# Start-up of the trunk: order of the Pool constants, the tensor engine's waits on them, and the first weight conversion on the scalar engine

A Trainium2 kernel in raw Bass, reviewed for correctness before it was run.

## The reference

~~~python
import math
import jax, jax.numpy as jnp
from jax import lax
import numpy as np
D_MODEL = 1024
BATCH = 1
SEQ = 512
DEPTH = 2
DEC_BATCH = 8
DEC_SEQ = 16
PAST_LEN = 1024
CHUNK = 64
N_HEADS = 16
HEAD_DIM = D_MODEL // N_HEADS
SB_BLOCK = 128
POOL_WINDOWS = (2, 4, 8, 16)
N_POOL_GROUPS = len(POOL_WINDOWS)
POOL_GROUP = D_MODEL // N_POOL_GROUPS
POOL_MAX = max(POOL_WINDOWS)
D_FF = ((8 * D_MODEL // 3 + 255) // 256) * 256
PLE_DIM = 256
N_POOL = (DEPTH + 1) // 2
N_SB = DEPTH // 2
ALPHA = (2.0 * DEPTH) ** 0.25
BETA = (8.0 * DEPTH) ** -0.25
LN_EPS = 1e-5
SB_SCALE = 1.0 / math.sqrt(HEAD_DIM)
kernel_name = "streaming_pool_stickbreak_hybrid"
def layer_norm(x, g, b):
    xf = x.astype(jnp.float32)
    mu = jnp.mean(xf, axis=-1, keepdims=True)
    var = jnp.mean(jnp.square(xf - mu), axis=-1, keepdims=True)
    y = (xf - mu) * lax.rsqrt(var + LN_EPS)
    return (y * g.astype(jnp.float32) + b.astype(jnp.float32)).astype(x.dtype)
def swiglu(x, w1, w3, w2):
    return (jax.nn.silu(x @ w1) * (x @ w3)) @ w2
def pool_mixer(x, prev, pos0, w_grp, scale):
    B, S, D = x.shape
    xe = jnp.concatenate([prev.astype(x.dtype), x], axis=1)
    cs = lax.cumsum(xe.astype(jnp.float32), axis=1)
    cs = jnp.concatenate([jnp.zeros((B, 1, D), jnp.float32), cs], axis=1)
    end = cs[:, POOL_MAX:]
    pos = pos0 + jnp.arange(S)
    outs = []
    for g, w in enumerate(POOL_WINDOWS):
        sl = slice(g * POOL_GROUP, (g + 1) * POOL_GROUP)
        start = cs[:, POOL_MAX - w:POOL_MAX - w + S, sl]
        cnt = jnp.minimum(w, pos + 1).astype(jnp.float32)
        mean = (end[..., sl] - start) / cnt[None, :, None]
        outs.append(mean - x[..., sl].astype(jnp.float32))
    y = jnp.stack(outs, axis=2).astype(x.dtype)
    y = jnp.einsum('bsgc,gcd->bsgd', y, w_grp).reshape(B, S, D) * scale
    new_prev = xe[:, -(POOL_MAX - 1):]
    return y, new_prev
def sb_core(q, k, v, q_pos, k_pos):
    z = jnp.einsum('bqhd,bkhd->bhqk', q, k, preferred_element_type=jnp.float32) * SB_SCALE
    mask = k_pos[None, :] < q_pos[:, None]
    log_keep = jnp.where(mask, jax.nn.log_sigmoid(-z), 0.0)
    after = lax.cumsum(log_keep, axis=3, reverse=True) - log_keep
    w = jnp.where(mask, jnp.exp(jax.nn.log_sigmoid(z) + after), 0.0)
    return jnp.einsum('bhqk,bkhd->bqhd', w.astype(v.dtype), v)
def sb_qkv(x, w_in):
    B, S, _ = x.shape
    qkv = (x @ w_in).reshape(B, S, 3, N_HEADS, HEAD_DIM)
    return qkv[:, :, 0], qkv[:, :, 1], qkv[:, :, 2]
def sb_prompt(x, w_in, w_out):
    B, S, D = x.shape
    q, k, v = sb_qkv(x, w_in)
    nblk = S // SB_BLOCK
    qb = q.reshape(B, nblk, SB_BLOCK, N_HEADS, HEAD_DIM).transpose(1, 0, 2, 3, 4)
    pb = jnp.arange(S).reshape(nblk, SB_BLOCK)
    kpos = jnp.arange(S)
    o = lax.map(lambda a: sb_core(a[0], k, v, a[1], kpos), (qb, pb))
    o = o.transpose(1, 0, 2, 3, 4).reshape(B, S, D)
    return o @ w_out, k, v
def sb_sample(x, k_cache, v_cache, w_in, w_out):
    B, S, D = x.shape
    q, k, v = sb_qkv(x, w_in)
    k_all = jnp.concatenate([k_cache.astype(k.dtype), k], axis=1)
    v_all = jnp.concatenate([v_cache.astype(v.dtype), v], axis=1)
    past = k_cache.shape[1]
    q_pos = past + jnp.arange(S)
    k_pos = jnp.arange(past + S)
    o = sb_core(q, k_all, v_all, q_pos, k_pos).reshape(B, S, D)
    return o @ w_out, k, v
def setup_inputs(seed: int = 0) -> dict:
    key = jax.random.key(seed)
    ks = jax.random.split(key, 20)
    nrm = jax.random.normal
    f32 = jnp.float32
    return {
        "x_prompt": nrm(ks[0], (BATCH, SEQ, D_MODEL), f32),
        "x_sample": nrm(ks[1], (DEC_BATCH, DEC_SEQ, D_MODEL), f32),
        "cache_k": nrm(ks[2], (N_SB, DEC_BATCH, PAST_LEN, N_HEADS, HEAD_DIM), f32),
        "cache_v": nrm(ks[3], (N_SB, DEC_BATCH, PAST_LEN, N_HEADS, HEAD_DIM), f32),
        "state_pool": nrm(ks[4], (N_POOL, DEC_BATCH, POOL_MAX - 1, D_MODEL), f32),
        "p_prompt": nrm(ks[5], (DEPTH, BATCH, SEQ, PLE_DIM), f32),
        "p_sample": nrm(ks[6], (DEPTH, DEC_BATCH, DEC_SEQ, PLE_DIM), f32),
        "ln_g": 1.0 + 0.02 * nrm(ks[7], (DEPTH, 4, D_MODEL), f32),
        "ln_b": 0.02 * nrm(ks[8], (DEPTH, 4, D_MODEL), f32),
        "ffn_w1": nrm(ks[9], (DEPTH, 2, D_MODEL, D_FF), f32) * D_MODEL ** -0.5,
        "ffn_w3": nrm(ks[10], (DEPTH, 2, D_MODEL, D_FF), f32) * D_MODEL ** -0.5,
        "ffn_w2": nrm(ks[11], (DEPTH, 2, D_FF, D_MODEL), f32) * (D_FF ** -0.5 * BETA),
        "pool_w": nrm(ks[12], (N_POOL, N_POOL_GROUPS, POOL_GROUP, POOL_GROUP), f32) * (POOL_GROUP ** -0.5 * BETA),
        "pool_scale": 1.0 + 0.02 * nrm(ks[13], (N_POOL, D_MODEL), f32),
        "sb_w_in": nrm(ks[14], (N_SB, D_MODEL, 3 * D_MODEL), f32) * D_MODEL ** -0.5,
        "sb_w_out": nrm(ks[15], (N_SB, D_MODEL, D_MODEL), f32) * (D_MODEL ** -0.5 * BETA),
        "ple_w_gate": nrm(ks[16], (DEPTH, D_MODEL, D_MODEL), f32) * D_MODEL ** -0.5,
        "ple_b_gate": 0.02 * nrm(ks[17], (DEPTH, D_MODEL), f32),
        "ple_w_proj": nrm(ks[18], (DEPTH, PLE_DIM, D_MODEL), f32) * (PLE_DIM ** -0.5 * BETA),
    }
def reference(x_prompt, x_sample, cache_k, cache_v, state_pool, p_prompt, p_sample,
              ln_g, ln_b, ffn_w1, ffn_w3, ffn_w2, pool_w, pool_scale,
              sb_w_in, sb_w_out, ple_w_gate, ple_b_gate, ple_w_proj):
    def half_ffn(x, i, n):
        h = 0.5 * swiglu(x, ffn_w1[i, n], ffn_w3[i, n], ffn_w2[i, n])
        return layer_norm(ALPHA * x + h, ln_g[i, 2 * n], ln_b[i, 2 * n])
    def post_mixer(x, m, p_i, i):
        x = layer_norm(ALPHA * x + m, ln_g[i, 1], ln_b[i, 1])
        x = half_ffn(x, i, 1)
        gate = jax.nn.sigmoid(x @ ple_w_gate[i] + ple_b_gate[i])
        e = p_i @ ple_w_proj[i]
        return layer_norm(ALPHA * x + gate * e, ln_g[i, 3], ln_b[i, 3])
    xp, xs = x_prompt, x_sample
    kp_l, vp_l, ks_l, vs_l, pp_l, ps_l = [], [], [], [], [], []
    for i in range(DEPTH):
        xp = half_ffn(xp, i, 0)
        xs = half_ffn(xs, i, 0)
        j = i // 2
        if i % 2 == 0:
            prev0 = jnp.zeros((xp.shape[0], POOL_MAX - 1, D_MODEL), xp.dtype)
            mp, np_ = pool_mixer(xp, prev0, 0, pool_w[j], pool_scale[j])
            ms, ns_ = pool_mixer(xs, state_pool[j], state_pool.shape[2] * 0 + PAST_LEN, pool_w[j], pool_scale[j])
            pp_l.append(np_)
            ps_l.append(ns_)
        else:
            mp, kp, vp = sb_prompt(xp, sb_w_in[j], sb_w_out[j])
            ms, kn, vn = sb_sample(xs, cache_k[j], cache_v[j], sb_w_in[j], sb_w_out[j])
            kp_l.append(kp); vp_l.append(vp); ks_l.append(kn); vs_l.append(vn)
        xp = post_mixer(xp, mp, p_prompt[i], i)
        xs = post_mixer(xs, ms, p_sample[i], i)
    new_k_prompt = jnp.stack(kp_l)
    new_v_prompt = jnp.stack(vp_l)
    new_k_sample = jnp.stack(ks_l)
    new_v_sample = jnp.stack(vs_l)
    new_pool_prompt = jnp.stack(pp_l)
    new_pool_sample = jnp.stack(ps_l)
    return (xp, xs, new_k_prompt, new_v_prompt, new_k_sample, new_v_sample, new_pool_prompt, new_pool_sample)
_drawn_inputs = setup_inputs
def setup_inputs(seed=0):
    import zlib
    import numpy as np
    out = dict(_drawn_inputs(seed))
    spreads = {}
    factors = {'pool_scale': 23.673, 'ple_b_gate': 27.28}
    for name, (base, spread) in spreads.items():
        noise = np.random.default_rng([zlib.crc32(name.encode()), seed]).standard_normal(out[name].shape)
        drawn = base * np.exp(spread * noise) if base else spread * noise
        out[name] = __import__('jax').numpy.asarray(drawn.astype(out[name].dtype))
    for name, factor in factors.items():
        out[name] = (out[name] * factor).astype(out[name].dtype)
    return out
~~~

## The kernel before

This version passed the check below.

Parts that the change does not touch are left out, as marked.

~~~python
from contextlib import ExitStack
import concourse.bass as bass
from concourse import mybir
P = 128
D_MODEL = 1024
SEQ = 512
DEPTH = 2
DEC_BATCH = 8
DEC_SEQ = 16
PAST = 1024
HEADS = 16
HEAD_DIM = D_MODEL // HEADS
WINDOWS = (2, 4, 8, 16)
PREV = max(WINDOWS) - 1
D_FF = 2816
PLE = 256
ALPHA = (2.0 * DEPTH) ** 0.25
EPS = 1e-5
SCALE = HEAD_DIM ** -0.5
MASKED = -(2.0 ** 99)
TOKENS = SEQ + DEC_BATCH * DEC_SEQ
TILES = TOKENS // P
PROMPT_TILES = SEQ // P
DC = D_MODEL // P
FC = D_FF // P
FH = FC // 2
PAIRS = HEADS // 2
# ... lines 28 to 30 left out
SIGN = -(1 << 31)
ALU = mybir.AluOpType
ACT = mybir.ActivationFunctionType
CUT = 3 * P
PART = (slice(0, CUT), slice(CUT, TOKENS))
RING = 7
RAWS = 3
DH = D_MODEL // 2
UNITS = [("p", 0, 0), ("p", 1, 0), ("s", 0), ("p", 0, 1), ("p", 1, 1), ("s", 1), ("p", 0, 2), ("p", 1, 2), ("s", 2),
         ("s", 3)]
NU = len(UNITS)
SAMPLE_AT = [u for u, unit in enumerate(UNITS) if unit[0] == "s"]
TWO_HEADS_AT = [u for u, unit in enumerate(UNITS) if unit[0] == "p" and unit[1] == 0]
PART_AT = (384, 896, 0)
PART_COLS = (512, 384, 512)
SB = 4
QK_SLOTS = 2
CAUSAL = [unit for unit in UNITS if unit[0] == "p"]
STEP_EVENTS = {
# ... lines 50 to 60 left out
OF_NEXT = ("qA", "qB", "kA", "kB", "kt4", "kt1")
ON_ACT = ("qA", "qB", "kA", "kB", "kt4")
# ... lines 63 to 151 left out
def streaming_trunk(nc, x_prompt, x_sample, cache_k, cache_v, state_pool, p_prompt, p_sample, ln_g, ln_b, ffn_w1,
# ... lines 153 to 163 left out
    with ExitStack() as ctx:
        def sb(name, shape, dt=F32):
            return ctx.enter_context(nc.sbuf_tensor(name, shape, dt))
        def sem(name):
            return ctx.enter_context(nc.semaphore(name))
        x = sb("x", [P, TILES, D_MODEL])
        act = sb("act", [P, TOKENS])
        ident = sb("ident", [P, P])
        ident_r = sb("ident_r", [P, P], F32R)
        neg_tri = sb("neg_tri", [P, P], F32R)
# ... lines 174 to 183 left out
        at = {k: ctx.enter_context(nc.sbuf_tensor("region_" + k, [P, n // 4], F32)) for k, n in sizes.items()}
        used = dict.fromkeys(sizes, 0)
        def place(where, name, shape, dt=F32, start=None):
# ... lines 187 to 191 left out
            assert used[where] <= sizes[where], (name, used[where], sizes[where])
            base = nc.lookup_mls(at[where].name).memorylocations[0].addr
            return nc.alloc_sbuf_tensor_at(name, shape, dt, offset=base + start)
        xt_hi = place("xt", "xt_hi", [P, DC, TOKENS], F32R)
        xt_lo = place("xt", "xt_lo", [P, DC, TOKENS], F32R)
# ... lines 197 to 238 left out
        ps = ctx.enter_context(nc.psum_tensor("ps", [P, 8, 512], F32))
        const_step = sem("const_step")
        const_r = sem("const_r")
        x_loaded = [sem(f"x_loaded{t}") for t in range(TILES)]
        w_loaded = [sem(f"w_loaded{s}") for s in range(RAWS)]
# ... lines 244 to 424 left out
        def attend(pe, split_of, feature_major, out_early):
# ... lines 426 to 439 left out
            def keys_to_tokens(i, key):
# ... lines 441 to 443 left out
                for t in range(PROMPT_TILES) if key[0] == "kt4" else (PROMPT_TILES,):
                    ins = pe.transpose(ps[:, bank, (t % 4) * P:(t % 4 + 1) * P], k_t[i % 2][:, t * P:(t + 1) * P], ident[:])
                ins.then_inc(aux_full, 1)
            def cached_keys(i, key):
# ... lines 448 to 451 left out
                for kb in range(SB):
                    ins = pe.transpose(ps[:, bank, kb * P:(kb + 1) * P], k_raw[:, sample % 2, j, kb, :], ident[:])
                ins.then_inc(aux_full, 1)
            def own_totals(i, key):
# ... lines 456 to 462 left out
            def transpose_past(i, key):
                pe.wait_ge(past_saved, i + 1)
                bank = event_bank((i, key))
                for g in range(2):
                    ins = pe.transpose(ps[:, bank, g * P:(1 + g) * P], o_past[:, g, :], ident[:])
                ins.then_inc(aux_full, 1)
            def scores(i, u):
# ... lines 470 to 500 left out
            def suffix(i, u):
# ... lines 502 to 515 left out
                else:
                    su = UNITS[u][1]
                    pe.wait_ge(w_rows_done, 4 * i + su + 1)
                    for kb in range(SB):
                        ins = pe.transpose(z[:, kb * P:(kb + 1) * P], relu_s[:, su % 2, kb * P:(kb + 1) * P], ident[:])
                ins.then_inc(s_full, 1)
            def values(i, u):
# ... lines 523 to 696 left out
        def _(pool):
            step = [0]
            def link(ins):
                step[0] += 1
                ins.then_inc(const_step, 1)
                pool.wait_ge(const_step, step[0])
            def load_gb(st):
                for dst, src in zip(gains(st), (ln_g, ln_b)):
                    row = src[st.layer, st.ln:st.ln + 1, :]
                    pool.dma_start(dst[:, :], row.broadcast_to([P, D_MODEL])).then_inc(rows_loaded(st)[0], 16)
            def load_p(layer):
                pool.dma_start(p_tok[:, 0:PROMPT_TILES, :],
                               p_prompt[layer, 0].rearrange("(t p) d -> p t d", p=P)).then_inc(p_loaded, 16)
                pool.dma_start(p_tok[:, PROMPT_TILES, :],
                               p_sample[layer].rearrange("b s d -> (b s) d")).then_inc(p_loaded, 16)
            def build_bands():
                nw = len(WINDOWS)
                steps = [0]
                def link(ins):
                    steps[0] += 1
                    ins.then_inc(band_step, 1)
                    pool.wait_ge(band_step, steps[0])
                def keep(view, base, pattern, slope):
                    return pool.affine_select(out=view, in_=view, compare_op=ALU.is_ge, fill=0.0, base=base,
                                              pattern=pattern, channel_multiplier=slope)
                for k, w in enumerate(WINDOWS):
                    pool.memset(band[:, k], 1.0 / w)
                    pool.memset(band_prev[:, k], 1.0 / w)
                    ins = pool.memset(band_state[:, k], 1.0 / w)
                link(ins)
                for t in range(PREV):
                    k = next(k for k, w in enumerate(WINDOWS) if w > t + 1)
                    ins = pool.memset(band[:, k:, 0, t:t + 1], 1.0 / (t + 1))
                link(ins)
                for k, w in enumerate(WINDOWS):
                    keep(band[:, k], 0, [[0, 3], [1, P]], -1)
                    keep(band_prev[:, k], w - 1 - P, [[-1, PREV + 1]], 1)
                    ins = keep(band_state[:, k], w - 1 - PREV, [[-PREV, DEC_BATCH], [-1, DEC_SEQ]], 1)
                link(ins)
                for k, w in enumerate(WINDOWS):
                    keep(band[:, k], w - 1, [[0, 3], [-1, P]], 1)
                    ins = keep(band_state[:, k], PREV - 1, [[PREV, DEC_BATCH], [0, DEC_SEQ]], -1)
                link(ins)
                for k in range(nw):
                    ins = keep(band[:, k, 2], 0, [[-DEC_SEQ, DEC_BATCH], [0, DEC_SEQ]], 1)
                link(ins)
                for k in range(nw):
                    for kind in range(3):
                        ins = pool.tensor_tensor(band[:, k, kind], band[:, k, kind], ident[:], ALU.subtract)
                link(ins)
            norms = [st for st in stages if st.ln is not None]
            pool.memset(ident[:], 0.0)
            pool.memset(tri_f[:], -1.0)
            pool.memset(ones_f[:], -1.0)
            pool.memset(eps[:], EPS)
            pool.memset(one[:], 1.0)
            link(pool.memset(mask_f[:], 0.0))
            link(pool.affine_select(out=ident[:], in_=ident[:], compare_op=ALU.not_equal, fill=1.0, base=0,
                                    pattern=[[-1, P]], channel_multiplier=1))
            link(pool.affine_select(out=tri_f[:], in_=tri_f[:], compare_op=ALU.is_ge, fill=0.0, base=0,
                                    pattern=[[-1, P]], channel_multiplier=1))
            link(pool.affine_select(out=mask_f[:], in_=mask_f[:], compare_op=ALU.is_gt, fill=MASKED, base=0,
                                    pattern=[[0, 3], [1, P]], channel_multiplier=-1))
            own = mask_f[:, 0, :].rearrange("p (b s) -> p b s", s=DEC_SEQ)
            link(pool.affine_select(out=own, in_=own, compare_op=ALU.is_ge, fill=MASKED, base=0,
                                    pattern=[[-DEC_SEQ, DEC_BATCH], [0, DEC_SEQ]], channel_multiplier=1))
            build_bands()
            pool.wait_ge(w_hi_done, 4)
            load_gb(norms[0])
            for st in stages:
                if st.kind == "pool":
                    pool.wait_ge(acc_full, st.y0)
                    pool.dma_start(state_t[:, :], state_pool[0].rearrange("b r d -> (b r) d")).then_inc(state_loaded, 16)
                    load_gb(st)
                    window = st.prev
                    pool.wait_ge(x_norm, window.norm0 + PROMPT_TILES)
                    pool.dma_start(new_pool_prompt[0, 0], x[P - PREV:P, PROMPT_TILES - 1, :]).then_inc(rows_stored, 16)
                    pool.wait_ge(x_norm, window.norm0 + TILES)
                    for n in range(DEC_BATCH):
                        lo = (n + 1) * DEC_SEQ - PREV
                        pool.dma_start(new_pool_sample[0, n], x[lo:lo + PREV, PROMPT_TILES, :]).then_inc(pool_stored, 16)
                    load_gb(norms[2])
                    pool.wait_ge(piece_full, window.piece_at(TILES - 1))
                    load_p(0)
                if st.kind == "embed":
                    pool.wait_ge(acc_full, st.y0)
                    pool.dma_start(gate_bias[:, :], ple_b_gate[st.layer:st.layer + 1, :].broadcast_to([P, D_MODEL])
                                   ).then_inc(bias_loaded, 16)
                    pool.wait_ge(x_norm, st.norm0)
                    load_gb(st)
                    if st.layer == 0:
                        pool.wait_ge(x_norm, st.norm0 + TILES)
                        load_gb(norms[4])
                if st.kind == "v":
                    pool.wait_ge(acc_full, st.y0)
                    pool.memset(q_blk0[:], 0.0).then_inc(q_blk_zero, 1)
                    pool.memset(q_blk1[:], 0.0).then_inc(q_blk_zero, 1)
                    for n in range(2 * TILES):
                        dh, t = divmod(n, TILES)
                        dst = v_out[:, t, dh * DH:(dh + 1) * DH] if t < PROMPT_TILES else vs_out[:, dh * DH:(dh + 1) * DH]
                        pool.wait_ge(v_done, n + 1)
                        pool.dma_start(dst.rearrange("p (c f) -> p c f", f=P), v_tok[:, 4 * dh:4 * dh + 4, t, :]
                                       ).then_inc(v_stored, 16)
                if st.kind == "attention":
                    def split_o(c):
                        if c == 0:
# ... lines 803 to 842 left out
        def _(se):
# ... lines 844 to 865 left out
            def deviation(st, t):
                se.wait_ge(stat_done, st.norm0 + t + 1)
                se.activation(std[:, t:t + 1], mv[:, t, 1:2], ACT.Sqrt, bias=eps[:, 0:1]).then_inc(std_done, 1)
            def hi(st, t):
                if st.then == "none":
                    return
# ... lines 872 to 980 left out
                    sample_rows(i, 2)
                    exp_ln(g + 4)
                    softplus_hi(i, 3)
                    if follows:
                        evacuate_event((i + 1, ("qB",)))
                    softplus_hi(i, 4)
                    weights(g + 2)
                    weights(g + 3)
                    exp_ln(g + 5)
                    turned(i, 2, 0)
                    sample_rows(i, 5)
                    turned(i, 2, 1)
                    exp_ln(g + 6)
                    weights(g + 4)
                    exp_ln(g + 7)
                    softplus_hi(i, 6)
                    if follows:
                        cvt_to(first_qk + 2 * i + 5)
                    softplus_hi(i, 7)
                    if follows:
                        evacuate_event((i + 1, ("kA",)))
                    weights(g + 5)
                    turned(i, 3, 0)
                    exp_ln(g + 8)
                    weights(g + 6)
                    if follows:
                        evacuate_event((i + 1, ("kB",)))
                    turned(i, 3, 1)
                    sample_rows(i, 8)
                    weights(g + 7)
                    if follows:
                        turned(i + 1, 0, 0)
                    exp_ln(g + 9)
                    if last:
                        cvt_to(first_out + 3)
                    if follows:
                        evacuate_event((i + 1, ("kt4",)))
                weights(NU * PAIRS - 2)
                cvt_to(first_out + 4)
                save_prompt(PAIRS - 1)
                sample_rows(PAIRS - 1, 9)
                weights(NU * PAIRS - 1)
                save_samples(PAIRS - 1)
                split_o(PAIRS - 1)
            for st in stages:
                prev = st.prev
                if st.kind == "load":
                    for t in range(3):
                        hi(st, t)
                    cvt_to(4)
                if st.kind == "gu":
                    if st.head:
                        se.preload_act_table(ACT.Silu)
                    last_of = {}
                    for n, (p, i) in enumerate(st.order(), st.part0 + 1):
                        se.wait_ge(gate_full, n)
                        if p in last_of:
                            se.wait_ge(h_lo_done, last_of[p])
                        last_of[p] = n
                        se.activation(act[:, PART[p]], ps[:, 2 * ((n - 1) % 2), 0:PART[p].stop - PART[p].start],
                                      ACT.Silu).then_inc(act_done, 1)
                        first = st.head and n == st.part0 + 1
                        if first:
                            hi(prev, 3)
                        se.wait_ge(prod_done, n)
                        se.activation(h_hi[:, i, PART[p]], act[:, PART[p]], ACT.Copy).then_inc(h_hi_done, 1)
                        if first:
                            hi(prev, 4)
                            before_attention(st, st.u0 + 5)
                        if st.head and n == st.part0 + 2:
                            before_attention(st, st.u0 + RING)
                        if p == 1:
                            before_attention(st, st.u0 + 2 * i + 2 + RING)
                if st.kind in ("down", "out"):
                    m = st.per_dh
                    if st.kind == "out":
                        cvt_to(st.u0 + RING)
                    before_attention(st, st.u0 + m + RING)
                    if st.ln is None:
                        before_attention(st, st.u0 + 2 * m + RING)
                        continue
                    deviation(st, 0)
                    deviation(st, 1)
                    hi(st, 0)
                    deviation(st, 2)
                    hi(st, 1)
                    deviation(st, 3)
                    before_attention(st, st.u0 + m + RING + 2)
                    hi(st, 2)
                    before_attention(st, st.u0 + m + RING + 3)
                    deviation(st, 4)
                if st.kind == "embed":
                    def sigmoid(n):
                        se.wait_ge(e_bias, st.gate0 + n + 1)
                        se.activation(e_act[:, n % 2, :], e_act[:, n % 2, :], ACT.Sigmoid).then_inc(e_sig, 1)
                    se.preload_act_table(ACT.Sigmoid)
                    sigmoid(0)
                    hi(prev, 3)
                    sigmoid(1)
                    hi(prev, 4)
                    cvt_to(st.u0 + st.per_dh)
                    for c in range(PLE // P):
# ... lines 1083 to 1090 left out
                    for t in range(TILES):
                        if t == 3:
                            hi(st, t - 1)
                        deviation(st, t)
                        if t in (1, 2):
                            hi(st, t - 1)
                        if t < TILES - 1:
                            sigmoid(TILES + t + 1)
# ... lines 1099 to 1101 left out
                if st.kind == "pool":
                    cvt_to(st.u0 + 2 + 4)
                    hi(prev, 3)
                    deviation(st, 0)
                    hi(prev, 4)
                    deviation(st, 1)
                    hi(st, 0)
                    deviation(st, 2)
                    hi(st, 1)
                    hi(st, 2)
                    deviation(st, 3)
                    deviation(st, 4)
                if st.kind == "v":
                    for n in range(2 * TILES):
# ... lines 1116 to 1121 left out
                        if n < 2:
                            hi(prev, 3 + n)
                        if n == 1:
                            cvt_to(st.u0 + RING)
# ... lines 1126 to 1132 left out
        def _(ve):
            step = [0]
            def link(ins):
                step[0] += 1
                ins.then_inc(dve_step, 1)
# ... lines 1138 to 1156 left out
            def moments(t, last_stats):
                link(last_stats)
                ve.bn_aggr(mv[:, t, :], stats[:, t, :]).then_inc(stat_done, 1)
            def evacuate(st, n):
# ... lines 1161 to 1185 left out
            def rescale(st, t):
                ve.wait_ge(std_done, st.norm0 + t + 1)
                link(ve.reciprocal(rstd[:, t:t + 1], std[:, t:t + 1]))
                ve.wait_ge(x_centred, st.norm0 + t + 1)
                ve.scalar_tensor_tensor(x[:, t, :], x[:, t, :], rstd[:, t:t + 1], gains(st)[1][:, :],
                                        ALU.mult, ALU.add).then_inc(x_norm, 1)
            def rescale_last(st, t):
                ve.wait_ge(std_done, st.norm0 + t + 1)
                link(ve.reciprocal(rstd[:, t:t + 1], std[:, t:t + 1]))
                ve.wait_ge(x_centred, st.norm0 + t + 1)
                for dh in range(2):
# ... lines 1197 to 1304 left out
                    softplus(i, 0)
                    softplus(i, 1)
                    if follows:
                        cvt_to(first_qk + 2 * i + 4)
                    neg_abs(g + 2)
                    turned(i, 1, 0)
                    evacuate_event((i, ("tot",)))
                    neg_abs(g + 3)
                    sample_sums(i, 2)
                    if last:
                        cvt_to(first_out + 2)
                    neg_abs(g + 4)
                    turned(i, 1, 1)
                    softplus(i, 3)
                    softplus(i, 4)
                    if i:
                        evacuate_event((i - 1, ("past",)))
                    neg_abs(g + 5)
                    turned(i, 2, 0)
                    sample_sums(i, 5)
                    if follows:
                        sample_queries(i + 1)
                    neg_abs(g + 6)
                    neg_abs(g + 7)
                    turned(i, 2, 1)
                    softplus(i, 6)
                    softplus(i, 7)
                    if follows:
                        cvt_to(first_qk + 2 * i + 5)
                    neg_abs(g + 8)
                    turned(i, 3, 0)
                    if last:
                        turned(i, 3, 1)
                    sample_sums(i, 8)
                    if follows:
                        turned(i, 3, 1)
                    neg_abs(g + 9)
                    if follows:
                        turned(i + 1, 0, 0)
                    sample_sums(i, 9)
                    if follows:
                        evacuate_event((i + 1, ("kt1",)))
                    if last:
                        cvt_to(first_out + 3)
                cvt_to(first_out + 4)
                evacuate_event((PAIRS - 1, ("past",)))
                split_o(PAIRS - 1)
            ve.wait_ge(const_step, 5)
            ve.tensor_copy(ident_r[:], ident[:])
            ve.tensor_copy(neg_tri[:], tri_f[:])
            ve.tensor_copy(neg_ones[:], ones_f[:])
            ve.tensor_copy(mask_r[:], mask_f[:]).then_inc(const_r, 1)
            for st in stages:
                prev = st.prev
                if st.kind == "load":
                    for t in range(3):
                        low(st, t)
                    cvt_to(4)
                if st.kind == "gu":
                    if st.head:
                        low(prev, 3)
                    for n, (p, i) in enumerate(st.order(), st.part0 + 1):
                        ve.wait_ge(act_done, n)
                        ve.wait_ge(up_full, n)
                        ve.scalar_tensor_tensor(act[:, PART[p]], act[:, PART[p]], 0.5,
                                                ps[:, 2 * ((n - 1) % 2) + 1, 0:PART[p].stop - PART[p].start],
                                                ALU.mult, ALU.mult).then_inc(prod_done, 1)
                        if st.head and n == st.part0 + 1:
                            low(prev, 4)
                        ve.wait_ge(h_hi_done, n)
                        ve.tensor_tensor(h_lo[:, i, PART[p]], act[:, PART[p]], h_hi[:, i, PART[p]].bitcast(F32),
                                         ALU.subtract).then_inc(h_lo_done, 1)
                        if st.head and n == st.part0 + 1:
                            before_attention(st, st.u0 + 5)
                        if st.head and n == st.part0 + 2:
                            before_attention(st, st.u0 + RING)
                        if p == 1:
                            before_attention(st, st.u0 + 2 * i + 2 + RING)
                if st.kind in ("down", "out"):
                    m = st.per_dh
                    if st.kind == "out":
                        cvt_to(st.u0 + RING)
                    for n in range(4):
                        evacuate(st, n)
                    before_attention(st, st.u0 + m - 1 + RING)
                    evacuate(st, 4)
                    before_attention(st, st.u0 + m + RING)
                    if st.ln is None:
                        for n in range(5, 9):
                            evacuate(st, n)
                        before_attention(st, st.u0 + m + 3 + RING)
                        evacuate(st, 9)
                        before_attention(st, st.u0 + 2 * m + RING)
                        continue
                    for t in range(TILES):
# ... lines 1400 to 1495 left out
        def _(pe):
# ... lines 1497 to 1520 left out
                        ins = mm(ps[:, bank, 0:n], ring[:, slot_of(u), hl, c * P:(c + 1) * P], xx[:, c, cols],
                                 c == 0 and part == 0, c == DC - 1 and part == 2)
                return ins
            def token_major(bank, x_hi, x_lo, c, t, u, at, first, last):
                cols = slice(t * P, (t + 1) * P)
                for hl, xx in ((0, x_hi), (0, x_lo), (1, x_hi)):
                    ins = mm(ps[:, bank, :], xx[:, c, cols], ring[:, slot_of(u), hl, at:at + DH],
                             first and hl == 0 and xx is x_hi, last and hl == 1)
                return ins
            def out_early(n):
                pe.wait_ge(wt_done, NU * PAIRS - 3 + n)
                for c in range(DC - 1):
                    pe.wait_ge(o_lo_done, c + 1)
                    if c % 2 == 0:
                        split_of(out_stage.u0 + c // 2)
                    token_major(n % 4, xt_hi, xt_lo, c, n, out_stage.u0 + c // 2, (c % 2) * DH, c == 0, False)
            def piece_banks(k):
                if k > 3:
                    pe.wait_ge(piece_lo, k - 2)
                return piece_bank(k)
            def turn(st, t):
                if st.then == "none":
                    return
                if st.kind == "load":
                    pe.wait_ge(x_loaded[t], 16)
                else:
                    pe.wait_ge(x_norm, st.norm0 + t + 1)
                k = st.piece_at(t)
                bank = piece_banks(k)
                if st.then == "window" and t == 0:
                    pe.wait_ge(band_step, 6)
                if st.then == "window" and t == PROMPT_TILES:
                    pe.wait_ge(state_loaded, 16)
                for c in range(DC):
                    out = ps[:, bank + c // 4, (c % 4) * P:(c % 4 + 1) * P]
                    chunk = slice(c * P, (c + 1) * P)
                    if st.then == "split":
                        ins = pe.transpose(out, x[:, t, chunk], ident[:])
                        continue
                    window = c * len(WINDOWS) // DC
                    kind = 2 if t == PROMPT_TILES else min(t, 1)
                    ins = mm(out, x[:, t, chunk], band[:, window, kind, :], c % 4 == 0, True)
                    if kind == 2:
                        ins = mm(out, state_t[:, chunk], band_state[0:DEC_BATCH * PREV, window, :], False, True)
                    elif t:
                        ins = mm(out[:, 0:PREV], x[96:P, t - 1, chunk], band_prev[96:P, window, 0:PREV], False, True)
                ins.then_inc(piece_full, 1)
            pe.wait_ge(const_step, 5)
            pe.wait_ge(const_r, 1)
            for st in stages:
                prev = st.prev
                if st.kind == "load":
                    for t in range(3):
                        turn(st, t)
                if st.kind == "gu":
                    y_end = st.y0
                    for n, (p, i) in enumerate(st.order(), st.part0 + 1):
                        bank = 2 * ((n - 1) % 2)
                        u = st.u0 + 2 * i
                        place_in_stage = n - st.part0
                        if st.head and p == 1 and i == 0:
                            pe.wait_ge(piece_lo, prev.piece_at(4))
                        if p == 0 and not (st.head and place_in_stage == 1):
                            split_of(u)
                        if place_in_stage > 2:
                            pe.wait_ge(act_done, n - 2)
                        elif y_end:
                            pe.wait_ge(x_upd, y_end - (1 if place_in_stage == 1 else 0))
                        if st.head and place_in_stage == 1:
                            feature_major_head(st, u, bank).then_inc(gate_full, 1)
                            turn(prev, 3)
                        else:
                            feature_major(u, p, bank).then_inc(gate_full, 1)
                        if p == 0:
                            split_of(u + 1)
                        if place_in_stage > 2:
                            pe.wait_ge(prod_done, n - 2)
                        elif y_end:
                            pe.wait_ge(x_upd, y_end - (1 if place_in_stage == 1 and prev.kind in ("pool", "embed") else 0))
                        feature_major(u + 1, p, bank + 1).then_inc(up_full, 1)
                        if st.head and place_in_stage == 1:
                            turn(prev, 4)
                if st.kind in ("down", "out"):
                    k_chunks, x_hi, x_lo = (FH, h_hi, h_lo) if st.kind == "down" else (DC, xt_hi, xt_lo)
                    counted = {"down": 5, "out": 3}[st.kind]
                    for n in range(2 * TILES):
                        dh, t = divmod(n, TILES)
                        if st.kind == "out" and n < 4:
                            if n == 0:
                                pe.wait_ge(last_lo_done, 1)
                                split_of(st.u0 + 3)
                            token_major(n % 4, x_hi, x_lo, DC - 1, t, st.u0 + 3, DH, False, True
                                        ).then_inc(acc_full, 1)
                            continue
                        if n >= 4:
                            pe.wait_ge(x_upd, st.y0 + n - 3)
# ... lines 1617 to 1637 left out
                if st.kind == "embed":
# ... lines 1639 to 1669 left out
                    def turn_inputs(c):
# ... lines 1671 to 1674 left out
                        for t in range(TILES):
                            ins = pe.transpose(ps[:, bank + t // 4, (t % 4) * P:(t % 4 + 1) * P],
                                               p_tok[:, t, c * P:(c + 1) * P], ident[:])
                        ins.then_inc(piece_full, 1)
                    gate(0)
# ... lines 1680 to 1691 left out
                if st.kind == "pool":
                    def mix(t):
                        bank = 2 - 2 * (t % 2)
                        pe.wait_ge(piece_lo, prev.piece_at(t))
                        pe.wait_ge(x_upd, st.y0 + (-2, 0, 1, 2, 3)[t])
                        if t == 0:
                            split_of(st.u0)
                            split_of(st.u0 + 1)
                        width = D_MODEL // len(WINDOWS)
                        for g in range(len(WINDOWS)):
                            out = ps[:, bank + g // 2, (g % 2) * width:(g % 2 + 1) * width]
                            for c in range(2):
                                for hl, xx in ((0, xt_hi), (0, xt_lo), (1, xt_hi)):
                                    ins = mm(out, xx[:, 2 * g + c, t * P:(t + 1) * P],
                                             ring[:, slot_of(st.u0 + c), hl, g * width:(g + 1) * width],
                                             g % 2 == 0 and c == 0 and hl == 0 and xx is xt_hi, c == 1 and hl == 1)
                        ins.then_inc(acc_full, 1)
                    mix(0)
                    turn(prev, 3)
                    mix(1)
                    turn(prev, 4)
                    mix(2)
                    mix(3)
                    turn(st, 0)
                    mix(4)
                    turn(st, 1)
                    turn(st, 2)
                if st.kind == "v":
                    for n in range(2 * TILES):
                        dh, t = divmod(n, TILES)
                        if n >= 4:
                            pe.wait_ge(v_done, n - 3)
                        elif n < 2:
                            pe.wait_ge(x_upd, st.y0 - 1 + n)
                        if dh == 0:
                            pe.wait_ge(piece_lo, prev.piece_at(t))
                        for c in range(DC):
                            u = st.u0 + dh * st.per_dh + c // 2
                            if t == 0 and c % 2 == 0:
                                split_of(u)
                            ins = token_major(n % 4, xt_hi, xt_lo, c, t, u, (c % 2) * DH, c == 0, c == DC - 1)
                            if t == TILES - 1 and c % 2 == 1 and c // 2 < 3:
                                ins.then_inc(w_free, 1)
                        ins.then_inc(v_full, 1)
                        if n < 2:
                            turn(prev, 3 + n)
                if st.kind == "attention":
                    attend(pe, split_of, feature_major, out_early)
_INS = ["x_prompt", "x_sample", "cache_k", "cache_v", "state_pool", "p_prompt", "p_sample", "ln_g", "ln_b", "ffn_w1",
        "ffn_w3", "ffn_w2", "pool_w", "pool_scale", "sb_w_in", "sb_w_out", "ple_w_gate", "ple_b_gate", "ple_w_proj"]
_OUTS = [(1, SEQ, D_MODEL), (DEC_BATCH, DEC_SEQ, D_MODEL), (1, 1, SEQ, HEADS, HEAD_DIM), (1, 1, SEQ, HEADS, HEAD_DIM),
         (1, DEC_BATCH, DEC_SEQ, HEADS, HEAD_DIM), (1, DEC_BATCH, DEC_SEQ, HEADS, HEAD_DIM), (1, 1, PREV, D_MODEL),
         (1, DEC_BATCH, PREV, D_MODEL)]
def kernel(**inputs):
    import numpy as _np
    import concourse.bacc as _bacc
    from concourse import mybir as _mybir
    from concourse.bass_utils import run_bass_kernel_spmd as _run
    nc = _bacc.Bacc("TRN2", target_bir_lowering=False, num_devices=1)
    arrays, args = {}, []
    for name in _INS:
        a = _np.ascontiguousarray(inputs[name])
        arrays[f"in_{name}_dram"] = a
        args.append(nc.dram_tensor(f"in_{name}_dram", a.shape, _mybir.dt.from_np(a.dtype), kind="ExternalInput").ap())
    for n, shape in enumerate(_OUTS):
        args.append(nc.dram_tensor(f"out_{n}_dram", shape, _mybir.dt.float32, kind="ExternalOutput").ap())
    streaming_trunk(nc, *args)
    r = _run(nc, [arrays], core_ids=[0])
    return tuple(r.results[0][f"out_{n}_dram"] for n in range(len(_OUTS)))
~~~

## The change

The change shortens the start of the kernel. Pool builds the identity matrix first, so the tensor engine can begin transposing the input tiles after two constant steps. The tensor engine no longer waits there for the triangular and mask constants or their float32r copies; it waits for those just before attention, where they are first used. The scalar engine converts the first weight unit between the second and third input tiles, so that weights are ready sooner.

~~~diff
--- before.py
+++ after.py
@@ -744,16 +744,16 @@
                     for kind in range(3):
                         ins = pool.tensor_tensor(band[:, k, kind], band[:, k, kind], ident[:], ALU.subtract)
                 link(ins)
             norms = [st for st in stages if st.ln is not None]
-            pool.memset(ident[:], 0.0)
+            link(pool.memset(ident[:], 0.0))
+            link(pool.affine_select(out=ident[:], in_=ident[:], compare_op=ALU.not_equal, fill=1.0, base=0,
+                                    pattern=[[-1, P]], channel_multiplier=1))
             pool.memset(tri_f[:], -1.0)
             pool.memset(ones_f[:], -1.0)
             pool.memset(eps[:], EPS)
             pool.memset(one[:], 1.0)
             link(pool.memset(mask_f[:], 0.0))
-            link(pool.affine_select(out=ident[:], in_=ident[:], compare_op=ALU.not_equal, fill=1.0, base=0,
-                                    pattern=[[-1, P]], channel_multiplier=1))
             link(pool.affine_select(out=tri_f[:], in_=tri_f[:], compare_op=ALU.is_ge, fill=0.0, base=0,
                                     pattern=[[-1, P]], channel_multiplier=1))
             link(pool.affine_select(out=mask_f[:], in_=mask_f[:], compare_op=ALU.is_gt, fill=MASKED, base=0,
                                     pattern=[[0, 3], [1, P]], channel_multiplier=-1))
@@ -1024,10 +1024,12 @@
                 split_o(PAIRS - 1)
             for st in stages:
                 prev = st.prev
                 if st.kind == "load":
-                    for t in range(3):
-                        hi(st, t)
+                    hi(st, 0)
+                    hi(st, 1)
+                    cvt_to(1)
+                    hi(st, 2)
                     cvt_to(4)
                 if st.kind == "gu":
                     if st.head:
                         se.preload_act_table(ACT.Silu)
@@ -1348,9 +1350,9 @@
                         cvt_to(first_out + 3)
                 cvt_to(first_out + 4)
                 evacuate_event((PAIRS - 1, ("past",)))
                 split_o(PAIRS - 1)
-            ve.wait_ge(const_step, 5)
+            ve.wait_ge(const_step, 6)
             ve.tensor_copy(ident_r[:], ident[:])
             ve.tensor_copy(neg_tri[:], tri_f[:])
             ve.tensor_copy(neg_ones[:], ones_f[:])
             ve.tensor_copy(mask_r[:], mask_f[:]).then_inc(const_r, 1)
@@ -1564,10 +1566,9 @@
                         ins = mm(out, state_t[:, chunk], band_state[0:DEC_BATCH * PREV, window, :], False, True)
                     elif t:
                         ins = mm(out[:, 0:PREV], x[96:P, t - 1, chunk], band_prev[96:P, window, 0:PREV], False, True)
                 ins.then_inc(piece_full, 1)
-            pe.wait_ge(const_step, 5)
-            pe.wait_ge(const_r, 1)
+            pe.wait_ge(const_step, 2)
             for st in stages:
                 prev = st.prev
                 if st.kind == "load":
                     for t in range(3):
@@ -1735,8 +1736,10 @@
                         ins.then_inc(v_full, 1)
                         if n < 2:
                             turn(prev, 3 + n)
                 if st.kind == "attention":
+                    pe.wait_ge(const_step, 6)
+                    pe.wait_ge(const_r, 1)
                     attend(pe, split_of, feature_major, out_early)
 _INS = ["x_prompt", "x_sample", "cache_k", "cache_v", "state_pool", "p_prompt", "p_sample", "ln_g", "ln_b", "ffn_w1",
         "ffn_w3", "ffn_w2", "pool_w", "pool_scale", "sb_w_in", "sb_w_out", "ple_w_gate", "ple_b_gate", "ple_w_proj"]
 _OUTS = [(1, SEQ, D_MODEL), (DEC_BATCH, DEC_SEQ, D_MODEL), (1, 1, SEQ, HEADS, HEAD_DIM), (1, 1, SEQ, HEADS, HEAD_DIM),
~~~

## The check

The check is the build for the chip, then a run in the instruction-level simulator with its race detector on. The run must end, and the outputs must be finite and agree with the reference within bounds. The ways it can end:

A. it passes
B. a data race: two accesses to the same memory (SBUF, PSUM or DRAM) that nothing orders, a PSUM bank conflict among them
C. a semaphore race: a wait that different increments can meet, or an increment or clear that is not ordered with a wait and can change what the wait sees
D. deadlock or hang: instructions wait on each other for ever, whether the build finds the cycle, the simulator stops, or the run times out
E. NaN or inf turns up in an output or on the way
F. wrong values: finite, but they differ from the reference by more than the check allows
G. a read of memory that was never written or still holds another tile's data, or an access out of bounds
H. the build refuses the kernel: no space, an operand or instruction that the hardware rules do not allow, or a check of the builder such as low-precision accumulation
I. the chip stops the program with an error

## The review, before the run

**const_step counts.** Before, Pool linked the mask memset (1), ident select (2), tri select (3), mask select (4) and own select (5). Now it links the ident memset (1), ident select (2), mask memset (3), tri select (4), mask select (5) and own select (6). The vector engine's wait moves to `ve.wait_ge(const_step, 6)`, the true total. The tensor engine's `pe.wait_ge(const_step, 2)` is reached only when the identity select has completed. Only Pool is seen raising this semaphore, and `link` waits after every step, so value 2 cannot come from another increment.

**Pool against Pool.** The Trainium skill's page "GPSIMD Engine Reference" says consecutive Pool instructions do not order the cores against each other. Each select still sits behind a linked wait. ident is memset, linked, then selected. tri_f, ones_f, eps and one are memset before `link(pool.memset(mask_f[:], 0.0))`, the arrangement the earlier version passed with. `build_bands` reads ident after step 6.

**Tensor engine before attention.** `turn` for "load" uses x (`x_loaded[t]`) and ident (step 2). "window" turns read the bands behind `pe.wait_ge(band_step, 6)` and the state behind `state_loaded`. Embed transposes use ident. ident_r, neg_tri, neg_ones and mask_r are not read in any shown line before `attend`, which now follows `const_step` 6 and `const_r` 1. A hidden read after the first gate matmul would still be ordered. That matmul needs xt_lo, and the vector engine raises `piece_lo` only after its four constant copies in program order.

**Scalar engine's constants.** eps is read in `deviation` after `stat_done`, raised by a vector engine that has passed step 6. `one` belongs to attention. Any hidden scalar wait left at 5 would still cover eps and one, whose memsets precede step 3.

**cvt_to(1).** Unit order is unchanged: unit 0 moves ahead of `hi(st, 2)`, and units 1 to 3 follow. Unit 0 should need only its raw load, since with RAWS = 3 and RING = 7 neither buffer is being reused. The vector engine still runs low(0), low(1), low(2), then cvt_to(4). low(2) waits for hi(2), hi(2) waits for unit 0's load, and that load should wait for nothing. Unit 3 reuses raw slot 0 and needs the vector engine's unit 0, which comes after low(2). ACT has already done hi(2) by then, so no cycle forms. The load loop is hidden, but a first load that waited for the third piece would be strange.

**PSUM.** The first three pieces are still transposed without a reuse wait, as before. Pieces 4 and 5 keep `piece_lo` waits. Bank use by the gate and up matmuls is unchanged.

**Least trusted place.** tri_f, ones_f and mask_f are declared in hidden lines and may overlay a `place` region. The old `const_r` wait also held back `piece_full`, and through it ACT's first writes. Now `hi(st, 0..2)` into xt_hi and the early conversions into ring slots can run while the vector engine still reads those sources. The possible homes are:
- In the h region, the first write waits for `prod_done`, which follows the copies.
- In `act`, the Silu waits for `gate_full`, behind `piece_lo`.
- In xt_lo, the vector engine itself is the writer, but no shown wait holds its write behind the copies.
- In the gain rows, Pool waits for `w_hi_done` 4. Unit 3's raw reuse should put that after vector work.
- xt_hi or the first ring slots would race, and xt_lo could too. xt_hi is the first thing placed in its region, for data needed at once, which makes it an unlikely home.

**Numerics and shapes.** The same values go through the same instructions, so results do not change. ident is fully written before it is read.

A 0.82, B 0.09, C 0.01, D 0.03, E 0.01, F 0.02, G 0.01, H 0.01, I 0.00

Forecast: A

## The result

The version passed the check. It also gave the right result on a Trainium2 chip.

## An earlier try

An earlier version of this change failed with a data race:

~~~text
RaceCondition: Single-core race (core 0)
WRITE(mask_f_61) without proper synchronization with prior op READ(mask_f_61) which is DVE instruction #4, but this WRITE is only synchronized with DVE instructions through #0.
Prior Instruction I-4554 : DVE TensorCopy out=[dt.float32r@mask_r_set:[[384, 128], [1, 384]]] in=[dt.float32@mask_f_61_set:[[384, 128], [1, 384]]]  update:S[const_r]++1
Current Instruction I-1189 :  PL TensorScalarAffineSelect out=[dt.float32@mask_f_61_set:[[384, 128], [1, 128]]] in=[R[Pool_val_-251658240_1190], dt.float32@mask_f_61_set:[[384, 128], [1, 128]]] base=0 pattern=[[-16, 8], [0, 16]] channel_multiplier=1 compare_op=AluOpType.is_ge fill_value=nan  update:S[const_step]++1
~~~

From that version to this one:

~~~diff
--- before.py
+++ after.py
@@ -1345,19 +1345,19 @@
                         turned(i + 1, 0, 0)
                     sample_sums(i, 9)
                     if follows:
                         evacuate_event((i + 1, ("kt1",)))
                     if last:
                         cvt_to(first_out + 3)
                 cvt_to(first_out + 4)
                 evacuate_event((PAIRS - 1, ("past",)))
                 split_o(PAIRS - 1)
-            ve.wait_ge(const_step, 5)
+            ve.wait_ge(const_step, 6)
             ve.tensor_copy(ident_r[:], ident[:])
             ve.tensor_copy(neg_tri[:], tri_f[:])
             ve.tensor_copy(neg_ones[:], ones_f[:])
             ve.tensor_copy(mask_r[:], mask_f[:]).then_inc(const_r, 1)
             for st in stages:
                 prev = st.prev
                 if st.kind == "load":
                     for t in range(3):
                         low(st, t)
@@ -1731,19 +1731,19 @@
                             if t == 0 and c % 2 == 0:
                                 split_of(u)
                             ins = token_major(n % 4, xt_hi, xt_lo, c, t, u, (c % 2) * DH, c == 0, c == DC - 1)
                             if t == TILES - 1 and c % 2 == 1 and c // 2 < 3:
                                 ins.then_inc(w_free, 1)
                         ins.then_inc(v_full, 1)
                         if n < 2:
                             turn(prev, 3 + n)
                 if st.kind == "attention":
-                    pe.wait_ge(const_step, 5)
+                    pe.wait_ge(const_step, 6)
                     pe.wait_ge(const_r, 1)
                     attend(pe, split_of, feature_major, out_early)
 _INS = ["x_prompt", "x_sample", "cache_k", "cache_v", "state_pool", "p_prompt", "p_sample", "ln_g", "ln_b", "ffn_w1",
         "ffn_w3", "ffn_w2", "pool_w", "pool_scale", "sb_w_in", "sb_w_out", "ple_w_gate", "ple_b_gate", "ple_w_proj"]
 _OUTS = [(1, SEQ, D_MODEL), (DEC_BATCH, DEC_SEQ, D_MODEL), (1, 1, SEQ, HEADS, HEAD_DIM), (1, 1, SEQ, HEADS, HEAD_DIM),
          (1, DEC_BATCH, DEC_SEQ, HEADS, HEAD_DIM), (1, DEC_BATCH, DEC_SEQ, HEADS, HEAD_DIM), (1, 1, PREV, D_MODEL),
          (1, DEC_BATCH, PREV, D_MODEL)]
 def kernel(**inputs):
     import numpy as _np
~~~

## Which parts matter

Each of these was run through the same check:

- the change without its part at lines 748 to 748 (from `pool.memset(ident[:], 0.0)`) of the kernel before: deadlocked ("DeadlockException: Deadlock detected! / simulate(): machine quiescent with 56 timeline(s) still parked — deadlock: /   core 0 I-102: parked on SemWait { wait: SyncWait { sync_type: semaphore, id: 113, ant_name: Some("w_split"), wait_mode: sem_ge_imm, wait_value: Some(1), wait_reg: None }, receive_overhead_ns: 0 }")
- the change without its part at lines 1352 to 1352 (from `ve.wait_ge(const_step, 5)`) of the kernel before: failed with a data race ("RaceCondition: Single-core race (core 0) / WRITE(mask_f_61) without proper synchronization with prior op READ(mask_f_61) which is DVE instruction #4, but this WRITE is only synchronized with DVE instructions through #0. / Prior Instruction I-4554 : DVE TensorCopy out=[dt.float32r@mask_r_set:[[384, 128], [1, 384]]] in=[dt.float32@mask_f_61_set:[[384, 128], [1, 384]]]  update:S[const_r]++1")
- the change without its part at lines 1568 to 1569 (from `pe.wait_ge(const_step, 5)`) of the kernel before: passed the check

## Why

The riskiest place is the count on `const_step`. Pool's new order is:
- 1: the linked memset of ident
- 2: the identity select
- 3: `link(pool.memset(mask_f[:], 0.0))`
- 4: the tri select
- 5: the mask select
- 6: the `own` select, which writes a view of mask_f

There were five linked steps before, because the memset of ident was not linked. Linking it and moving the identity select up behind it put the mask memset at 3 instead of 1 and shifted the tri, mask and `own` selects up by one each; the identity select stays at 2.

The vector engine reads all four constants. `ve.wait_ge(const_step, 6)` puts the `own` select before `ve.tensor_copy(mask_r[:], mask_f[:]).then_inc(const_r, 1)`. With 5, the wait is met after the mask select while the `own` select may still be writing mask_f. The runs decide this. The earlier try kept 5 in both waits, and the run with only the vector wait left at 5 failed too. Both reports name the write to mask_f against the read by DVE instruction #4. The report's fuller text shows the Pool select with `pattern=[[-16, 8], [0, 16]]`, which is the `own` select.

The other direction was also run. Without the part at line 748, the memset of ident stands alone and unlinked. The old identity select is still deleted further down, so Pool links only four steps. In code order, the vector engine's wait for 6 stands before its four copies and its stage loop, and the increments that could meet it are Pool's four, all placed before `build_bands`. The count stops at 4 and the wait is never met, so the vector engine does no conversion. No cycle is needed. The printed message shows one of 56 parked timelines, waiting for `w_split` at 1. Which instruction raises `w_split` stands in lines left out, so its dependence on the vector engine is an inference.

The tensor engine starts with `pe.wait_ge(const_step, 2)`. Pool waits for its own step 1 before the identity select, so value 2 means ident is complete, and `turn` for "load" needs only ident and x. A wait for 1 would have let transposes meet the identity select still writing ident; that was not run. Ident is not written again in the shown lines, so later transposes are covered.

Leaving `pe.wait_ge(const_step, 5)` and `pe.wait_ge(const_r, 1)` at the start still passed. Removing them is therefore a matter of when the tensor engine starts, not of correctness. What that run leaves open is whether anything between the start and attention leans on them; the full version's pass under the race detector answers that for this run.

Before attention, `pe.wait_ge(const_r, 1)` already implies step 6, since the vector engine raises `const_r` only after its own wait for 6. The 6 in the tensor engine's wait there is thus redundant by reading; a run with only that wait left at 5 was not made.

`cvt_to(1)` between `hi(st, 1)` and `hi(st, 2)` moves the scalar engine's first conversion ahead of a tile. The body of `cvt_to` is left out. The pass shows that this order neither hangs nor races; no run without that part is shown, so its own effect is not settled. The homes of tri_f, ones_f and mask_f are left out as well, and for them the pass is the only evidence.

## On a chip

The simulator's pass leaves open behaviour that depends on real engine timing, and the right result on the Trainium2 chip supports the values without saying how much time was saved. The Trainium skill's page "GPSIMD Engine Reference" states that consecutive Pool instructions do not hold the cores back from each other, so one that reads partitions a different core wrote needs a semaphore wait. The memset of ident and its select work on the same partitions, so that hazard does not by itself make a chip depend on the wait in `link` between them, which the code has in any case.

## The review in hindsight

The forecast of A was right. The step that decided it was numbering Pool's linked instructions in the old and new order and setting the vector wait against that list: "The vector engine's wait moves to `ve.wait_ge(const_step, 6)`, the true total." That is the place where the earlier try, with 5, raced on mask_f.

The review also saw that the identity select keeps number 2, which is what the tensor engine's early wait needs.

Its least trust went to the unseen homes of the constants, with 0.09 on B. The pass reported no race there. The review did not spell out what a vector wait of 5 would expose, namely the `own` select still writing mask_f under the copy to mask_r; its own list of steps already held that.

The remark that `one` belongs to attention rested on no shown line; the pass, not the review, is what shows that no read of `one` raced in this run.

## What to carry to other kernels

When an instruction is newly linked to a counting semaphore, every wait on that semaphore has to be checked against the new numbering, on all engines. List the increments in their new order and write beside each wait which write it must cover; a wait one too low can pass silently over the last writer and show up as a data race. If an increment is lost instead, the wait for the full total is never met and the run deadlocks. Before starting early on a partial count, check that reaching the count implies that the last write to each buffer read before the next wait has completed.
